# A change to a kernel

A Trainium2 kernel in raw Bass. Each change is traced through the code before it is run; then its result is given, and at the end why.

## The inputs

From the reference program:

~~~python
D_MODEL = 1024
BATCH = 1
SEQ = 1024
DEPTH = 2
N_MIXERS = 2
PLE_DIM = 256
ROPE_THETA = 10000.0
NORM_EPS = 1e-6
Q_BLOCK = 128
MLA_HEADS = 8
MLA_Q_RANK = 256
MLA_KV_RANK = 256
MLA_NOPE_DIM = 128
MLA_ROPE_DIM = 64
MLA_V_DIM = 128
MLA_WIDTH = MLA_HEADS * MLA_V_DIM
MLA_SPLITS = [MLA_Q_RANK, MLA_Q_RANK + MLA_KV_RANK, MLA_Q_RANK + MLA_KV_RANK + MLA_ROPE_DIM]
MLA_IN = MLA_Q_RANK + MLA_KV_RANK + MLA_ROPE_DIM + MLA_WIDTH
DSA_HEADS = 8
DSA_KV_HEADS = 2
DSA_HEAD_DIM = 128
DSA_WIDTH = DSA_HEADS * DSA_HEAD_DIM
IDX_HEADS = 8
IDX_DIM = 64
TOPK_MAX = 256
DSA_SIZES = [DSA_WIDTH, DSA_KV_HEADS * DSA_HEAD_DIM, DSA_KV_HEADS * DSA_HEAD_DIM,
             IDX_HEADS * IDX_DIM, IDX_DIM, IDX_HEADS, DSA_WIDTH]
DSA_SPLITS = [int(v) for v in np.cumsum(DSA_SIZES)[:-1]]
DSA_IN = int(sum(DSA_SIZES))
N_MLA_LAYERS = (DEPTH + 1) // 2
N_DSA_LAYERS = DEPTH // 2
kernel_name = "hybrid_mla_dsa_gated_ple"
_drawn_inputs = setup_inputs
def setup_inputs(seed: int = 0) -> dict:
    key = jax.random.key(seed)
    ks = jax.random.split(key, 20)
    def w(k, shape, fan_in):
        return jax.random.normal(k, shape, jnp.float32) * (fan_in ** -0.5)
    def gain(k, shape):
        return 1.0 + 0.02 * jax.random.normal(k, shape, jnp.float32)
    x = jax.random.normal(ks[0], (BATCH, SEQ, D_MODEL), jnp.float32)
    p = jax.random.normal(ks[1], (DEPTH, BATCH, SEQ, PLE_DIM), jnp.float32)
    offset = jax.random.randint(ks[2], (BATCH, 1), 0, 1024, dtype=jnp.int32)
    positions = jnp.arange(SEQ, dtype=jnp.int32)[None, :] + offset
    return {
        "x": x,
        "p": p,
        "positions": positions,
        "norm_in": gain(ks[3], (DEPTH, D_MODEL)),
        "mla_w_in": w(ks[4], (N_MLA_LAYERS, D_MODEL, MLA_IN), D_MODEL),
        "mla_q_norm": gain(ks[5], (N_MLA_LAYERS, MLA_Q_RANK)),
        "mla_kv_norm": gain(ks[6], (N_MLA_LAYERS, MLA_KV_RANK)),
        "mla_w_uq": w(ks[7], (N_MLA_LAYERS, MLA_Q_RANK, MLA_HEADS * (MLA_NOPE_DIM + MLA_ROPE_DIM)), MLA_Q_RANK),
        "mla_w_uk": w(ks[8], (N_MLA_LAYERS, MLA_KV_RANK, MLA_HEADS, MLA_NOPE_DIM), MLA_KV_RANK),
        "mla_w_uv": w(ks[9], (N_MLA_LAYERS, MLA_KV_RANK, MLA_HEADS, MLA_V_DIM), MLA_KV_RANK),
        "mla_w_out": w(ks[10], (N_MLA_LAYERS, MLA_WIDTH, D_MODEL), MLA_WIDTH),
        "dsa_w_in": w(ks[11], (N_DSA_LAYERS, D_MODEL, DSA_IN), D_MODEL),
        "dsa_w_out": w(ks[12], (N_DSA_LAYERS, DSA_WIDTH, D_MODEL), DSA_WIDTH),
        "ple_w_proj": w(ks[13], (DEPTH, PLE_DIM, D_MODEL), PLE_DIM),
        "ple_norm": gain(ks[14], (DEPTH, D_MODEL)),
        "ple_w_gate": w(ks[15], (DEPTH, D_MODEL, D_MODEL), D_MODEL),
        "final_norm": gain(ks[16], (D_MODEL,)),
    }
def setup_inputs(seed=0):
    import zlib
    import numpy as np
    out = dict(_drawn_inputs(seed))
    spreads = {}
    factors = {'norm_in': 8.0,
     'mla_q_norm': 8.0,
     'mla_kv_norm': 8.0,
     'ple_norm': 78.048,
     'final_norm': 23.399}
    for name, (base, spread) in spreads.items():
        noise = np.random.default_rng([zlib.crc32(name.encode()), seed]).standard_normal(out[name].shape)
        drawn = base * np.exp(spread * noise) if base else spread * noise
        out[name] = __import__('jax').numpy.asarray(drawn.astype(out[name].dtype))
    for name, factor in factors.items():
        out[name] = (out[name] * factor).astype(out[name].dtype)
    return out
~~~

## The kernel

This version passes the check below. Parts that the changes do not touch are left out, as marked.

~~~python
from contextlib import ExitStack
import numpy as np
import concourse.bass as bass
from concourse import mybir
ALU = mybir.AluOpType
ACT = mybir.ActivationFunctionType
F32 = mybir.dt.float32
F32R = mybir.dt.float32r
U32 = mybir.dt.uint32
I32 = mybir.dt.int32
AX_X = mybir.AxisListType.X
P = 128
S = 1024
D = 1024
T = S // P
KD = D // P
CW = 512
HEADS = 8
RANK = 256
NOPE, ROPE_D = 128, 64
# ... lines 21 to 30 left out
PLE = 256
EPS = 1e-6
# ... lines 33 to 38 left out
ACT_TILES = [5, 6, 7]
# ... lines 40 to 47 left out
FIRST_AT = {3: 0, 4: 1, 5: 2, 6: 3, 7: 4}
# ... lines 49 to 66 left out
CHUNKS = [(lay, i) + c for lay in (0, 1) for i, c in enumerate(SEQ[lay])]
# ... lines 68 to 79 left out
def plan():
    steps, now = [], {n: 0 for n in DMA_SEMS + PLAIN_SEMS}
    bank_free = {b: [] for b in range(8)}
# ... lines 83 to 85 left out
    def add(kind, incs=None, ring=None, jobs=0, freed=None, wide=False, **kw):
        s = Step()
        s.kind, s.before = kind, dict(now)
        for n, k in (incs or {}).items():
            now[n] += k * (16 if n in DMA_SEMS else 1)
        s.after = dict(now)
        s.n = dict(kw)
        s.banks, s.free = [], []
        for j in range(jobs):
            if wide:
                first = (ring_at[ring] + 1) // 2 * 2 % 4
                ring_at[ring] = first + 2
                first += 4 if ring == "B" else 0
                banks = [first, first + 1]
            else:
                banks = [ring_at[ring] % 4 + (4 if ring == "B" else 0)]
                ring_at[ring] += 1
            need = {}
            for b in banks:
                for n, v in bank_free[b]:
                    need[n] = max(need.get(n, 0), v)
            s.banks.append(banks[0])
            s.free.append(sorted(need.items()))
            for b in banks:
                bank_free[b] = [(n, s.before[n] + j + 1) for n in freed]
        steps.append(s)
        return s
    def w(chunk, d, shared=False):
        lay, i, name, src, c0, n, buf = chunk
# ... lines 115 to 154 left out
    def split4(src, slot, ready, cols=CW, **kw):
# ... lines 156 to 159 left out
    def next_chunk(lay, i):
        at = [c[:2] for c in CHUNKS].index((lay, i)) + 1
# ... lines 162 to 165 left out
        s.banks, s.free = [wo_banks[t]], [[]]
# ... lines 167 to 170 left out
        bank_free[s.banks[0]] = [("xadd", now["xadd"] + t + 1)]
        wo_banks[t] = s.banks[0]
    def og_early(lay, t, more=False):
# ... lines 174 to 204 left out
    def z_chunk(lay, i, base, prefetch=True, extra=None):
# ... lines 206 to 219 left out
    def rope_job(lay, i, job, slot, extra_inc=None, **kw):
# ... lines 221 to 256 left out
    c_job(4, ring="B", group=None, parts=x_parts[1], tok=second_sums)
# ... lines 258 to 277 left out
        elif k in (4, 5):
# ... lines 279 to 341 left out
    z_chunk(0, 3, CW, prefetch=False, extra=z0_extra)
    att = {"n": 0}
    order = [6, 7, 0, 1, 4, 5, 2, 3]
    def s_step(lay, h, qb, q_ready, first=False, z_done=None, masks=0):
# ... lines 346 to 349 left out
        return dict(lay=lay, ps=n % 3, qb=qb, bank=s.banks[0], nb=s.after["nb"])
    def e_step(args):
        return add("E", {"ex": 1, "pn": 1}, **args).after["pn"]
    def t_step(lay, h, qb, pn, ps):
        jobs = qb // 4 + 1
# ... lines 355 to 436 left out
    def tail(lay, wo0, last_gain, pa_reader):
# ... lines 438 to 446 left out
        def xin(t, j):
            return add("xin", {"xin%d" % (n[0] % 2): 1}, lay=lay, t=t, j=j, slot=n[0] % 2,
                       wait_add=(now["xadd"] - 1) if n[0] >= 2 else None, rows_free=rows_free,
                       x2=now["x2_st"])
        p_at = {}
        def p_load(k):
            if k < 2 * T:
                slot = k % 2
                p_at[k] = add("p_load", {"p_ld%d" % slot: 1}, lay=lay, t=k % T, slot=slot,
                              reader=read_by["pst%d" % slot]).after["p_ld%d" % slot]
        for j in range(2):
            prev = None
            for t in range(T):
# ... lines 460 to 470 left out
                s = proj(lay, wo0 + j, t, ["xadd"], {"xadd": 1}, slot=slot, xin=x.after["xin%d" % slot], j=j, begun=begun,
                         heads=[d for d in range(KD) if begun is None or d not in begun_heads(lay, t)])
                if j == 1:
                    if prev:
                        norm_b(prev[0], 0, prev[1])
                    a = norm_a(t, 0, ("xadd", s.after["xadd"]), g1)
# ... lines 477 to 482 left out
        for j in range(2):
            prev = None
            for t in range(T):
                p_load(n + 1)
                if next_chunk(lay, gj + j):
                    w(next_chunk(lay, gj + j), t)
                    if j == 1:
                        w(next_chunk(1, 0), t)
                pslot = n % 2
                pt = add("p_split", {"hi": 1, "lo": 1}, lay=lay, t=t, slot=pslot, p_ld=p_at[n],
                         pp_done=now["b_full"])
# ... lines 494 to 500 stand in the diff
                    norm_b(last_rows[0], 0, last_rows[1])
                n += 1
                if j == 1 and lay == 0:
                    if prev:
                        norm_b(prev[0], 0, prev[1])
                    add("save_x", {"x2_st": 1}, t=t, ready=q.after["xadd"])
                    a = norm_a(t, 0, ("xadd", q.after["xadd"]), g2)
                    prev = (t, a.after["xn"])
                if j == 0 and t == T - 1 and lay == 1:
                    add("half_final", {"sq": 1, "grown": 1}, ready=q.after["xadd"], gain=g2)
                if j == 1 and lay == 1:
# ... lines 512 to 517 stand in the diff
            add("store_out", {"out_st": 2}, t=T - 1, fin=fin)
        read_by["G"] = ("xn", now["xn"])
        return prev
    cs = add("cs_load", {"cs_ld": 1}, pn=now["b_full"])
    last_rows = tail(0, 4, "in1", ("lo", now["lo"]))
    turn = [0]
    def next_ring():
        turn[0] += 1
        return "BA"[turn[0] % 2]
    def idx_scores(t, heads):
        keys = (t + 1) * P
        for h in heads:
            add("idx", {"b_full": 1, "relu": 1, "sc": 1}, ring=next_ring(), jobs=1, freed=["relu"],
# ... lines 531 to 535 left out
    def qi_job(t, ring="A"):
        rot[t] = rope_job(1, 1, t, t % 2, cs=cs.after["cs_ld"], stack_read=stack_read.get(t - 2), ring=ring,
                          x2=now["x2_st"]).after["rot"]
    def qi_split(t, ring="B"):
        ld = "qi_ld%d" % (t % 2)
        s = add("qi_split", {"b_full": 1, "hi": 1, "lo": 1, ld: 4}, ring=ring, jobs=1, freed=["lo"], slot=t % 2, rot=rot[t])
        stack_read[t] = s.after["hi"]
        qi_ready[t] = s.after[ld]
    def kv_job(t, ring="A"):
        slot = t % 2
        rope_job(1, 2, t, slot, extra_inc={"st%d" % slot: 1, "vcopy": 1}, st_before=now["st%d" % slot], ring=ring)
    def kv_weights(*rows):
        for d in rows:
# ... lines 549 to 579 left out
    def search_begin():
        if bits:
            first = not now["cand"]
            st = add("bit", {"cand": 1 if first else 0, "tally": len(ACT_TILES)}, bit=bits.pop(0), first=first)
# ... lines 584 to 597 left out
    for i in (3, 4):
        for t in range(T):
            ahead(next_chunk(1, i), t)
            slot = t % 2
            st = search_begin()
# ... lines 603 to 650 left out
    z_chunk(1, 6, CW, prefetch=False, extra=z_extra)
# ... lines 652 to 725 left out
    tail(1, 7, "final", ("lo", now["lo"]))
    return steps, now
def build(nc, x, x_t, in_cols, p, positions, norm_in, w_in0, q_norm, kv_norm, w_uq, w_uk, w_uv, w_out0, w_in1, w_out1,
# ... lines 729 to 732 left out
    gains = {"in0": norm_in[0:1, :], "in1": norm_in[1:2, :], "ple0": ple_norm[0:1, :], "ple1": ple_norm[1:2, :],
             "final": final_norm}
    with ExitStack() as ctx:
# ... lines 736 to 738 left out
        ring = [sb("ring_hi", 2 * KD * CW, F32R), sb("ring_lo", 2 * KD * CW, F32R)]
        kpe = [sb("kpe_hi", S, F32R), sb("kpe_lo", S, F32R)]
        head_w = [sb("head_w_hi", 1024, F32R), sb("head_w_lo", 1024, F32R)]
        p_t = [sb("p_t_hi", PLE, F32R), sb("p_t_lo", PLE, F32R)]
        ones_r = sb("ones_r", P, F32R)
        gcol = sb("gcol", KD)
        xr = sb("xr", T * D)
        raw = sb("raw", RAW_SLOTS * CW)
        p0 = sb("p0", 1024)
        p1 = sb("p1", 1024)
# ... lines 749 to 753 left out
        small = sb("small", 128)
        pos_i = sb("pos_i", T, I32)
        frq = sb("frq", NFREQ)
        wis = sb("wis", T * IDX_HEADS)
        bits_u = sb("bits_u", 6 * SPREAD, U32)
        psum = ctx.enter_context(nc.psum_tensor("psum", [P, 8 * CW], F32))
        sem = {n: ctx.enter_context(nc.semaphore(n)) for n in DMA_SEMS + PLAIN_SEMS}
        z_dram = [nc.dram_tensor("z_scratch%d" % l, [D, S], F32, kind="Internal").ap() for l in range(2)]
        x2_dram = nc.dram_tensor("x2_scratch", [S, D], F32, kind="Internal").ap()
        q_dram = nc.dram_tensor("q_scratch", [S, D], F32, kind="Internal").ap()
        kv_dram = nc.dram_tensor("kv_scratch", [S, CW], F32, kind="Internal").ap()
        pe_dram = nc.dram_tensor("pe_scratch", [P, HEADS, S], F32, kind="Internal").ap()
        cs_dram = nc.dram_tensor("cs_scratch", [P, 1024], F32, kind="Internal").ap()
        ms = small[:, 0:8]
        mean = small[:, 8:16]
# ... lines 769 to 774 stand in the diff
        posf = small[:, 40:48]
        nb, sm, ri = small[:, 51:54], small[:, 54:57], small[:, 57:60]
        cnt = small[:, 64:64 + SPREAD]
        need = small[:, 72:72 + SPREAD]
        most = small[:, 88:88 + SPREAD]
        u_bits, u_mask, u_cand, u_inc, u_minus, u_next = (bits_u[:, k * SPREAD:(k + 1) * SPREAD] for k in range(6))
        rows = [p0, p1, cs]
        def stack_at(t):
            return p1[:] if t % 2 == 0 else xr[:, 2 * D:3 * D]
        def turned_at(t):
            return t2[:] if t % 2 == 0 else xr[:, 3 * D:4 * D]
        def bank(b, n=CW):
            return psum[:, b * CW:b * CW + n]
# ... lines 788 to 791 left out
        def landing(g):
            if g in FIRST_AT:
                at = FIRST_AT[g] + 1 if FIRST_AT[g] == 4 else FIRST_AT[g]
                return (cs, gz, t2)[at // 2][:, at % 2 * CW:(at % 2 + 1) * CW]
            return raw[:, g % RAW_SLOTS * CW:(g % RAW_SLOTS + 1) * CW]
        def x_at(d, half):
            return xr[:, d * S + half * CW:d * S + (half + 1) * CW]
        def sq_acc(half):
            return p0[:, half * CW:(half + 1) * CW]
        def sq_slot(half, d):
            k = half * (KD - 1) + d - 1
            return p1[:, k % 2 * CW:(k % 2 + 1) * CW]
        def key_rows(job):
            return xr[:, (4 + job) * D + CW:(5 + job) * D]
        def low_keys(job):
            at = CW + job * 4 * ROPE_D
            return p0[:, at:at + 4 * ROPE_D].rearrange("p (t c) -> p t c", t=4)
        def rs_row(half):
            return xr[:, half * D + CW:(half + 1) * D]
        def w_at(part, buf, d, c0, n):
            if buf == SMALL:
                return head_w[part][:, d * P + c0:d * P + c0 + n]
            at = (buf * KD + d) * CW + c0
            return ring[part][:, at:at + n]
        CT0 = KD * CW
        PT0, V0, Q0, K0, PE0 = 0, 3072, 5120, 6144, 7168
        def pt_at(part, buf, kt, c0, n):
            at = PT0 + buf * 2048 + kt * 256 + c0
            return act[part][:, at:at + n]
        def pt_tiles(part, buf, qb, kt, kts):
            at = PT0 + buf * 2048 + kt * 256
            return act[part][:, at:at + kts * 256].rearrange("p (k c) -> p k c", c=256)[
# ... lines 824 to 826 left out
        def kT1(part, g, c0, n):
            at = (4 + c0 // CW) * S + g * CW + c0 % CW
            return act[part][:, at:at + n]
        def v1(part, g, c0, n):
            at = (6 + c0 // CW) * S + g * CW + c0 % CW
# ... lines 832 to 859 left out
        def side_at(t):
            at = 51 * P if t >= 5 else 59 * P
# ... lines 862 to 896 left out
        def scores_in(b, keys):
            at = b * CW + key_room(keys)
            return psum[:, at:at + keys]
        def keys_of(part, g, c0, n):
            if c0 // CW == (c0 + n - 1) // CW:
                return kT1(part, g, c0, n)
            at, turn = 4 * S + g * CW + c0, S - (CW - P)
# ... lines 904 to 906 left out
        def _(sp):
            for s in steps:
# ... lines 909 to 936 left out
                                         ).then_inc(sem["qi_ld%d" % n["slot"]], 16)
# ... lines 938 to 981 left out
                    sp.wait_ge(sem["b_full"], n["pn"])
                    sp.wait_ge(sem["cs_st"], 16)
                    sp.dma_start(cs[:], cs_dram).then_inc(sem["cs_ld"], 16)
                elif k == "z_last":
                    sp.wait_ge(sem["z_last"], 1)
                    sp.dma_start(z_dram[1][D - P:D, CW:2 * CW], late_gate()[0]).then_inc(sem["z_st1"], 16)
# ... lines 988 to 992 left out
                                 gate_rows(s)).then_inc(sem["z_st%d" % n["slot"]], 16)
                elif k == "proj" and n["name"] in ("q", "kv"):
# ... lines 995 to 1000 left out
                    sp.dma_start(dst, p1[:, n["slot"] * CW:(n["slot"] + 1) * CW]).then_inc(sem["st%d" % n["slot"]], 16)
# ... lines 1002 to 1006 left out
                    sp.dma_start(gz[:], z_dram[n["lay"]][h * P:(h + 1) * P, :]).then_inc(sem["z_ld"], 16)
                elif k == "xin":
                    sp.wait_ge(sem["b_full"], n["rows_free"])
                    if n["wait_add"] is not None:
                        sp.wait_ge(sem["xadd"], n["wait_add"])
# ... lines 1012 to 1016 left out
                                 src[t * P:(t + 1) * P, j * CW:(j + 1) * CW]).then_inc(sem["xin%d" % n["slot"]], 16)
# ... lines 1018 to 1022 left out
                                 ).then_inc(sem["p_ld%d" % n["slot"]], 16)
                elif k == "save_x":
                    sp.wait_ge(sem["xadd"], n["ready"])
                    t = n["t"]
                    sp.dma_start(x2_dram[t * P:(t + 1) * P, :], xr[:, t * D:(t + 1) * D]).then_inc(sem["x2_st"], 16)
# ... lines 1028 to 1042 left out
                elif k == "store_out" and n["t"] == T - 1:
                    t = n["t"]
                    sp.wait_ge(sem["fin_early"], 1)
                    sp.dma_start(out[t * P:(t + 1) * P, 0:CW], xr[:, t * D:t * D + CW]).then_inc(sem["out_st"], 16)
                    sp.wait_ge(sem["fin"], n["fin"])
                    sp.dma_start(out[t * P:(t + 1) * P, CW:D], xr[:, t * D + CW:(t + 1) * D]).then_inc(sem["out_st"], 16)
                elif k == "store_out":
                    sp.wait_ge(sem["fin"], n["fin"])
                    t = n["t"]
                    sp.dma_start(out[t * P:(t + 1) * P, :], xr[:, t * D:(t + 1) * D]).then_inc(sem["out_st"], 16)
            sp.wait_ge(sem["out_st"], total["out_st"])
        @block.gpsimd
        def _(pool):
            chain = [0]
            def linked(ins):
                chain[0] += 1
                ins.then_inc(sem["pool_chain"], 1)
                pool.wait_ge(sem["pool_chain"], chain[0])
            for s in steps:
# ... lines 1062 to 1103 left out
                elif k == "E":
                    row = rows[n["ps"]][:, 0:(n["qb"] + 1) * P]
                    pool.wait_ge(sem["ex"], s.after["ex"])
                    one_over = ri[:, n["ps"]:n["ps"] + 1]
                    linked(nc.gpsimd.tensor_tensor(one_over, sm[:, n["ps"]:n["ps"] + 1], minus_one, ALU.pow))
                    nc.gpsimd.tensor_scalar(row, row, one_over, 1.0, ALU.mult, ALU.mult).then_inc(sem["pn"], 1)
                elif k == "pool_mask":
                    pool.wait_ge(sem["found"], s.before["found"])
                    pool.wait_ge(sem["a_full"], n["a_full"])
                    nc.gpsimd.tensor_scalar(mask_at(n["t"]), score_at(n["t"]), -1.0, -NEG,
                                            ALU.add, ALU.mult).then_inc(sem["mask"], 1)
# ... lines 1115 to 1125 stand in the diff
                    c = 4 * n["half"]
                    pool.wait_ge(sem["tok_ms"], s.after["tok_ms"])
                    linked(nc.gpsimd.tensor_scalar(mean[:, c:c + 4], ms[:, c:c + 4], 1.0 / D, EPS, ALU.mult, ALU.add))
                    for t in range(c, c + 4, 2):
                        last = nc.gpsimd.tensor_tensor(rs[:, t:t + 2], mean[:, t:t + 2], minus_half, ALU.pow)
                    last.then_inc(sem["tok_rs"], 1)
                elif k == "proj" and n["name"] == "c":
                    c = 2 * n["slot"]
                    pool.wait_ge(sem["sq"], s.after["sq"])
                    linked(nc.gpsimd.tensor_scalar(lat_mean[:, c:c + 2], lat_ms[:, c:c + 2], 1.0 / RANK, EPS,
                                                   ALU.mult, ALU.add))
                    linked(nc.gpsimd.tensor_tensor(lat_rs[:, c:c + 2], lat_mean[:, c:c + 2], minus_half, ALU.pow))
                    t = n["job"]
                    nc.gpsimd.tensor_scalar(lat_rs[:, c:c + 2], lat_rs[:, c:c + 2], rs[:, t:t + 1], 1.0,
                                            ALU.mult, ALU.mult).then_inc(sem["rstd"], 1)
        @block.scalar
        def _(act_e):
            def split_hi(s, j, dst, src):
                act_e.wait_ge(sem["b_full"], s.before["b_full"] + j + 1)
                nc.scalar.activation(dst, src, ACT.Copy).then_inc(sem["hi"], 1)
            for s in steps:
                k, n = s.kind, s.n
                if k == "half_final":
# ... lines 1149 to 1158 stand in the diff
                    half = xr[:, t * D:t * D + CW]
                    nc.scalar.activation(half, half, ACT.Copy, scale=rs[:, t:t + 1]).then_inc(sem["fin_early"], 1)
                elif k in ("norm_a", "final"):
                    t = n["t"]
                    act_e.wait_ge(sem[n["ready"][0]] if k == "norm_a" else sem["xadd"],
                                  n["ready"][1] if k == "norm_a" else n["ready"])
                    dst = rows[n["slot"] if k == "norm_a" else 0]
                    nc.scalar.activation(dst[:], xr[:, t * D:(t + 1) * D], ACT.Square,
                                         accum_out=ms[:, t:t + 1]).then_inc(sem["sq"], 1)
# ... lines 1168 to 1173 left out
                elif k == "x_square":
                    d, half = n["d"], n["half"]
                    if d and s.before["xacc"] >= 2:
                        act_e.wait_ge(sem["xacc"], s.before["xacc"] - 1)
                    nc.scalar.activation(sq_slot(half, d) if d else sq_acc(half), x_at(d, half),
                                         ACT.Square).then_inc(sem["xsq"], 1)
                elif k == "dg":
                    act_e.wait_ge(sem["tok_rs"], 2)
                    for t in range(T):
# ... lines 1183 to 1185 left out
                elif k == "rb":
                    for j in range(2):
                        act_e.wait_ge(sem["b_full"], s.before["b_full"] + j + 1)
# ... lines 1189 to 1206 left out
                elif k == "qi_split":
                    ld = "qi_ld%d" % n["slot"]
                    if s.before[ld]:
                        act_e.wait_ge(sem[ld], s.before[ld])
# ... lines 1211 to 1217 left out
                    act_e.wait_ge(sem["b_full"], s.after["b_full"])
                    nc.scalar.activation(low_keys(n["job"]), in4(bank(s.banks[0]))[:, :, ROPE_D:2 * ROPE_D],
                                         ACT.Copy).then_inc(sem["k_low"], 1)
                elif k == "pe_split":
                    stored = "pe_st%d" % (n["t"] % 2)
                    if s.before[stored]:
                        act_e.wait_ge(sem[stored], s.before[stored])
                    act_e.wait_ge(sem["b_full"], s.after["b_full"])
                    nc.scalar.activation(turned_at(n["t"])[:, 0:CW].bitcast(F32R), bank(s.banks[0]), ACT.Copy,
                                         scale=MLA_SCALE).then_inc(sem["hi"], 1)
                elif k == "bit":
                    act_e.wait_ge(sem["cand"], s.after["cand"])
                    act_e.wait_ge(sem["lo"], s.before["lo"])
                    for t in ACT_TILES:
                        i = SEARCH.index(t)
                        if s.before["tally"] or t != ACT_TILES[0]:
                            act_e.wait_ge(sem["tally"], s.before["tally"] + ACT_TILES.index(t))
                        nc.scalar.activation(bank(6, (t + 1) * P), score_at(t), ACT.Sign,
                                             bias=u_cand.bitcast(F32)[:, i:i + 1], scale=-1.0,
                                             accum_out=cnt[:, i:i + 1]).then_inc(sem["tally"], 1)
                elif k == "silu_room":
                    act_e.wait_ge(sem["rot"], n["rot"])
                elif k == "sel":
# ... lines 1241 to 1245 left out
                    nc.scalar.activation(side_at(t), score_at(t), ACT.Sign, bias=u_cand.bitcast(F32)[:, i:i + 1],
                                         scale=-1.0, accum_out=cnt[:, i:i + 1]).then_inc(sem["sgn"], 1)
                elif k == "proj":
                    name, b = n["name"], s.banks[0]
                    if name == "z":
                        slot = n["slot"]
                        if n["lay"] == 0:
                            at = gz[:, slot * CW:(slot + 1) * CW]
                            act_e.wait_ge(sem["zr"], s.after["zr"])
                            nc.scalar.activation(at, at, ACT.Silu).then_inc(sem["zs"], 1)
                        else:
# ... lines 1257 to 1262 left out
                            if s.before["z_st%d" % slot]:
                                act_e.wait_ge(sem["z_st%d" % slot], s.before["z_st%d" % slot])
                            nc.scalar.activation(gate_rows(s), bank(b), ACT.Silu).then_inc(sem["zs"], 1)
                    elif name == "kiwi":
                        act_e.wait_ge(sem["a_full"], s.after["a_full"])
                        act_e.wait_ge(sem["xn"], s.before["xn"])
                        nc.scalar.activation(gz[:, n["slot"] * CW:(n["slot"] + 1) * CW], bank(b),
                                             ACT.Copy).then_inc(sem["fk"], 1)
                    elif name == "c":
# ... lines 1272 to 1275 left out
                        if t in (2, 3):
                            act_e.wait_ge(sem["sq"], 2 * (t - 1))
                        for r in range(2):
                            c = (t if t >= 2 else t + 2) * D + CW + r * RANK
                            nc.scalar.activation(xr[:, c:c + RANK], bank(b)[:, r * RANK:(r + 1) * RANK], ACT.Square,
                                                 scale=rs[:, t:t + 1],
                                                 accum_out=lat_ms[:, 2 * n["slot"] + r:2 * n["slot"] + r + 1]).then_inc(sem["sq"], 1)
                    elif name == "gate":
                        act_e.wait_ge(sem["a_full"], s.after["a_full"])
                        act_e.wait_ge(sem["xadd"], n["wait_add"])
                        nc.scalar.activation(p1[:, n["slot"] * CW:(n["slot"] + 1) * CW], bank(b),
                                             ACT.Sigmoid).then_inc(sem["sg"], 1)
                    elif name == "kv":
                        act_e.wait_ge(sem["a_full"], s.after["a_full"])
                        if n["st_before"]:
                            act_e.wait_ge(sem["st%d" % n["slot"]], n["st_before"])
                        c = n["slot"] * CW + 256
                        nc.scalar.activation(p1[:, c:c + 256], bank(b)[:, 256:512], ACT.Copy).then_inc(sem["vcopy"], 1)
                elif k == "p_split":
                    act_e.wait_ge(sem["p_ld%d" % n["slot"]], n["p_ld"])
                    act_e.wait_ge(sem["b_full"], n["pp_done"])
                    nc.scalar.activation(p_t[0][:], t2[:, n["slot"] * PLE:(n["slot"] + 1) * PLE],
                                         ACT.Copy).then_inc(sem["hi"], 1)
                elif k == "hproj":
                    b, j, name = s.banks[0], n["j"], n["name"]
                    at = {"q": Q0, "k": K0, "v": V0}[name]
                    act_e.wait_ge(sem["b_full"], s.after["b_full"])
# ... lines 1303 to 1307 left out
                    act_e.wait_ge(sem["b_full"], s.after["b_full"])
# ... lines 1309 to 1318 left out
                elif k == "E":
                    ps, keys = n["ps"], (n["qb"] + 1) * P
                    act_e.wait_ge(sem["nb"], n["nb"])
                    nc.scalar.activation(rows[ps][:, 0:keys], rows[ps][:, 0:keys], ACT.Exp, bias=nb[:, ps:ps + 1],
                                         scale=-1.0,
                                         accum_out=sm[:, ps:ps + 1]).then_inc(sem["ex"], 1)
# ... lines 1325 to 1331 left out
                    act_e.wait_ge(sem["b_full"], n["act_free"])
# ... lines 1333 to 1342 left out
        def _(dve):
            chain = [0]
            def linked(ins):
                chain[0] += 1
                ins.then_inc(sem["dve_chain"], 1)
                dve.wait_ge(sem["dve_chain"], chain[0])
            def split_lo(s, j, dst, src, hi):
                dve.wait_ge(sem["hi"], s.before["hi"] + j + 1)
                nc.vector.tensor_tensor(dst, src, hi.bitcast(F32), ALU.subtract).then_inc(sem["lo"], 1)
            def rotate(s, src, groups, half, c_ap, s_ap, dsts):
                pa = p0[:, 0:2 * groups * half].rearrange("p (g u e) -> p g u e", u=2, e=half)
                pb = src
                if s.before["rot"]:
                    dve.wait_ge(sem["rot"], s.before["rot"])
                nc.vector.tensor_tensor(pa, src, c_ap, ALU.mult)
                nc.vector.tensor_tensor(pb, src, s_ap, ALU.mult).then_inc(sem["rot_in"], 1)
# ... lines 1359 to 1371 left out
            for s in steps:
                k, n = s.kind, s.n
                if k == "x_split":
                    d, half = n["d"], n["half"]
                    dve.wait_ge(sem["hi"], s.after["hi"])
                    nc.vector.scalar_tensor_tensor(act_at(1, d, half * CW, CW), x_at(d, half), gcol[:, d:d + 1],
                                                   act_at(0, d, half * CW, CW).bitcast(F32),
                                                   ALU.mult, ALU.subtract).then_inc(sem["lo"], 1)
                elif k == "x_square" and n["d"]:
                    half, d = n["half"], n["d"]
                    dve.wait_ge(sem["xsq"], s.after["xsq"])
                    if s.before["xacc"]:
                        dve.wait_ge(sem["xacc"], s.before["xacc"])
# ... lines 1385 to 1387 left out
                    dve.wait_ge(sem["b_full"], s.after["b_full"])
                    nc.vector.tensor_copy(ms[:, c:c + 4], bank(s.banks[0], 4)).then_inc(sem["tok_ms"], 1)
                elif k == "dg":
                    dve.wait_ge(sem["dg_hi"], 1)
                    for t in range(T):
                        at = slice(t * P, (t + 1) * P)
# ... lines 1394 to 1396 left out
                elif k == "norm_a":
# ... lines 1398 to 1400 left out
                    nc.vector.scalar_tensor_tensor(rows[slot][:], xr[:, t * D:(t + 1) * D], rs[:, t:t + 1], gz[:],
                                                   ALU.mult, ALU.mult).then_inc(sem["xn"], 1)
# ... lines 1403 to 1413 left out
                elif k == "half_final":
                    dve.wait_ge(sem["sq"], s.after["sq"])
                    dve.wait_ge(sem["gain"], n["gain"])
                    half = xr[:, (T - 1) * D:(T - 1) * D + CW]
                    nc.vector.tensor_tensor(half, half, gz[:, 0:CW], ALU.mult).then_inc(sem["grown"], 1)
                elif k == "final":
# ... lines 1420 to 1424 left out
                    nc.vector.scalar_tensor_tensor(rw, rw, rs[:, t:t + 1], gz[:, c:D], ALU.mult, ALU.mult).then_inc(sem["fin"], 1)
# ... lines 1426 to 1432 left out
                elif k == "qi_split":
                    parts = qi_parts(n["slot"])
# ... lines 1435 to 1454 left out
                    dve.wait_ge(sem["b_full"], n["full"])
# ... lines 1456 to 1459 left out
                elif k == "pe_split":
                    both = turned_at(n["t"])
                    dve.wait_ge(sem["hi"], s.after["hi"])
                    nc.vector.scalar_tensor_tensor(both[:, CW:2 * CW].bitcast(F32R), bank(s.banks[0]), MLA_SCALE, both[:, 0:CW],
                                                   ALU.mult, ALU.subtract).then_inc(sem["lo"], 1)
                elif k == "proj":
                    name, b = n["name"], s.banks[0]
                    if name == "z" and n["lay"] == 0:
                        slot = n["slot"]
                        dve.wait_ge(sem["a_full"], s.after["a_full"])
                        if s.before["z_st%d" % slot]:
                            dve.wait_ge(sem["z_st%d" % slot], s.before["z_st%d" % slot])
                        nc.vector.tensor_tensor(gz[:, slot * CW:(slot + 1) * CW], bank(b), rs_row(n["half"]),
                                                ALU.mult).then_inc(sem["zr"], 1)
                    elif name == "kpe":
# ... lines 1475 to 1477 left out
                        nc.vector.tensor_tensor(key_rows(slot), bank(b), rs_row(n["half"]),
                                                ALU.mult).then_inc(sem["fk"], 1)
                    elif name in ("qi", "kv", "q"):
                        dve.wait_ge(sem["a_full"], s.after["a_full"])
                        slot, job = n["slot"], n["job"]
                        st = p1[:, slot * CW:(slot + 1) * CW]
# ... lines 1484 to 1491 left out
                        else:
# ... lines 1493 to 1495 left out
                            if n["st_before"]:
                                dve.wait_ge(sem["st%d" % slot], n["st_before"])
                            rotate(s, bank(b, g * HD).rearrange("p (g u e) -> p g u e", u=2, e=HALF), g, HALF,
                                   trig_tile(cos_all, job, 1, g), trig_tile(sin_all, job, 1, g),
                                   [st[:, 0:g * HD].rearrange("p (g u e) -> p g u e", u=2, e=HALF)])
                    elif name == "c":
                        dve.wait_ge(sem["rstd"], s.after["rstd"])
                        dve.wait_ge(sem["lat_ld"], 32)
                        for r in range(2):
                            c = n["job"] * D + r * RANK
                            last = nc.vector.scalar_tensor_tensor(
                                xr[:, c:c + RANK], bank(b)[:, r * RANK:(r + 1) * RANK],
                                lat_rs[:, 2 * n["slot"] + r:2 * n["slot"] + r + 1], t2[:, r * RANK:(r + 1) * RANK],
                                ALU.mult, ALU.mult)
                        last.then_inc(sem["xn"], 1)
                    elif name == "wo":
                        dve.wait_ge(sem["a_full"], s.after["a_full"])
                        dve.wait_ge(sem["xin%d" % n["slot"]], n["xin"])
                        c = n["job"] * D + n["j"] * CW
                        nc.vector.tensor_tensor(xr[:, c:c + CW], bank(b), p1[:, n["slot"] * CW:(n["slot"] + 1) * CW],
                                                ALU.add).then_inc(sem["xadd"], 1)
                elif k == "key_back":
                    b, job = s.banks[0], n["job"]
                    dve.wait_ge(sem["b_full"], s.after["b_full"])
# ... lines 1520 to 1525 left out
                    else:
                        nc.vector.tensor_scalar(
                            wis[:].rearrange("p (t h) -> p t h", h=IDX_HEADS)[:, 4 * job:4 * job + 4, :],
                            v[:, :, IDX_DIM:IDX_DIM + IDX_HEADS], W_IDX_SCALE, None, ALU.mult).then_inc(sem["widx"], 1)
                    dup = (p1, t2)[n["lay"]][:, job * CW:(job + 1) * CW].rearrange(
                        "p (t r u e) -> p t r u e", t=4, r=2, u=2)
                    rotate(s, v[:, :, 0:64].rearrange("p t (u e) -> p t u e", u=2), 4, 32,
                           trig_tiles(cos_all, 4 * job), trig_tiles(sin_all, 4 * job),
# ... lines 1534 to 1545 stand in the diff
                    b, j, name = s.banks[0], n["j"], n["name"]
                    at = {"q": Q0, "k": K0, "v": V0}[name]
                    if name == "q":
                        dve.wait_ge(sem["hi"], s.after["hi"])
                        nc.vector.scalar_tensor_tensor(region(1, at, j * CW, CW), bank(b), MLA_SCALE,
                                                       region(0, at, j * CW, CW).bitcast(F32),
                                                       ALU.mult, ALU.subtract).then_inc(sem["lo"], 1)
                    else:
                        split_lo(s, 0, region(1, at, j * CW, CW), bank(b), region(0, at, j * CW, CW))
                elif k == "idx":
                    t = n["t"]
                    dst = score_at(t)
                    dve.wait_ge(sem["widx"], s.before["widx"])
                    h, k = n["h"], s.before["sc"]
# ... lines 1560 to 1566 left out
                    if h == 0:
                        nc.vector.tensor_scalar(dst, src, wcol, None, ALU.mult).then_inc(sem["sc"], 1)
                    else:
                        nc.vector.scalar_tensor_tensor(dst, src, wcol, dst, ALU.mult, ALU.add).then_inc(sem["sc"], 1)
# ... lines 1571 to 1574 left out
                elif k == "bit":
# ... lines 1576 to 1583 left out
                    for i, t in enumerate(SEARCH):
                        if t not in ACT_TILES:
                            linked(nc.vector.tensor_scalar(gz[:, 0:(t + 1) * P], score_at(t), cand[:, i:i + 1], 0.0,
                                                           ALU.is_lt, ALU.add, accum_out=cnt[:, i:i + 1]))
# ... lines 1588 to 1628 left out
                elif k == "sel":
# ... lines 1630 to 1633 left out
                    if s.before["found"]:
                        dve.wait_ge(sem["found"], s.before["found"])
# ... lines 1636 to 1642 left out
                elif k == "z_grown":
                    grown = late_gate()[1]
                    dve.wait_ge(sem["zs"], n["ready"])
# ... lines 1646 to 1650 left out
                elif k == "z_last":
                    gate, grown = late_gate()
                    dve.wait_ge(sem["z_grown"], 5)
                    nc.vector.tensor_tensor(gate, gate, grown, ALU.mult).then_inc(sem["z_last"], 1)
                elif k == "mask_first":
                    t = n["t"]
                    dve.wait_ge(sem["found"], s.before["found"])
                    linked(nc.vector.tensor_scalar(mask_first(t), score_at(t), -1.0, -NEG, ALU.add, ALU.mult))
                elif k == "mask":
                    t = n["t"]
                    dve.wait_ge(sem["found"], s.before["found"])
# ... lines 1662 to 1686 left out
                elif k == "T":
                    for j, b in enumerate(s.banks):
                        kts = min(4, n["qb"] + 1 - 4 * j)
                        parts = [pt_tiles(part, n["pbuf"], n["qb"], 4 * j, kts) for part in range(2)]
                        split_lo(s, j, parts[1], in4(bank(b, kts * P)), parts[0])
                elif k == "PV":
                    h, g = n["h"], n["g"]
                    dve.wait_ge(sem["b_full"], s.after["b_full"])
                    dve.wait_ge(sem["z_ld"], n["z_ld"])
                    dst = xr[:].rearrange("p (t c) -> p t c", c=D)[:, 2 * g:2 * g + 2, h * P:(h + 1) * P]
                    nc.vector.tensor_tensor(dst, in4(bank(s.banks[0], 256)), in4(gz[:, g * 256:(g + 1) * 256]),
                                            ALU.mult).then_inc(sem["og"], 1)
                elif k == "og_split":
                    t = n["t"]
                    for i, run in enumerate(OG_RUNS(n["heads"])):
                        a, b = run[0], run[-1] + 1
                        dve.wait_ge(sem["hi"], s.before["hi"] + i + 1)
# ... lines 1704 to 1710 left out
        def _(pe):
            def product(dst, lhs, rhs, start, stop):
                nc.tensor.matmul(dst, lhs(1), rhs(0), start=start, stop=False)
                nc.tensor.matmul(dst, lhs(0), rhs(1), start=False, stop=False)
                return nc.tensor.matmul(dst, lhs(0), rhs(0), start=False, stop=stop)
            def bank_free(s, j=0):
                for name, v in s.free[j]:
                    pe.wait_ge(sem[name], v)
# ... lines 1719 to 1726 left out
                last.then_inc(sem["b_full"], 1)
# ... lines 1728 to 1730 left out
            for s in steps:
# ... lines 1732 to 1739 left out
                        last.then_inc(sem["b_full"], 1)
# ... lines 1741 to 1749 left out
                        last.then_inc(sem["b_full"], 1)
                elif k == "split4":
                    pe.wait_ge(sem[n["ready"][0]], n["ready"][1])
# ... lines 1753 to 1760 left out
                    last.then_inc(sem["b_full"], 1)
# ... lines 1762 to 1767 left out
                    last.then_inc(sem["b_full"], 1)
# ... lines 1769 to 1774 left out
                    last.then_inc(sem["b_full"], 1)
# ... lines 1776 to 1784 left out
                    last.then_inc(sem["b_full"], 1)
# ... lines 1786 to 1791 left out
                    last.then_inc(sem["b_full"], 1)
                elif k == "wo_head":
                    pe.wait_ge(sem["lo"], n["ready"])
# ... lines 1795 to 1799 left out
                elif k == "proj":
                    name, b, buf = n["name"], s.banks[0], n["buf"]
                    if name == "c" and n["group"]:
                        if n["job"]:
                            continue
                        for d in range(KD):
                            pe.wait_ge(sem["lo"], n["parts"][d])
# ... lines 1807 to 1809 left out
                            for one_of in n["group"]:
                                if d == 0:
                                    bank_free(one_of)
                                t = one_of.n["job"]
                                last = product(bank(one_of.banks[0]), lambda part: act_at(part, d, t * P, P),
# ... lines 1815 to 1818 left out
                    bank_free(s)
                    if not n["parts"]:
                        pe.wait_ge(sem["lo"], n["act"])
                    if n["half"] is not None:
                        half, m = n["half"], n["job"] % 4 if name == "z" else 0
                        for d in range(KD):
# ... lines 1825 to 1830 left out
                            last = product(bank(b), lambda part: w_at(part, buf, d, m * P, P),
                                           lambda part: act_at(part, d, half * CW, CW), d == 0, d == KD - 1)
                    elif name == "wo":
                        t = n["job"]
                        for d in n["heads"]:
                            pe.wait_ge(sem[n["w_ready"][d][0]], n["w_ready"][d][1])
                            last = product(bank(b), lambda part: act_at(part, d, t * P, P),
                                           lambda part: w_at(part, buf, d, 0, CW),
                                           n["begun"] is None and d == n["heads"][0], d == n["heads"][-1])
                    else:
                        t = n["job"]
                        for d in range(KD):
                            pe.wait_ge(sem[n["w_ready"][d][0]], n["w_ready"][d][1])
                            if n["parts"]:
                                pe.wait_ge(sem["lo"], n["parts"][d])
                                if d == KD - 2:
                                    token_sums(n["tok"])
                            last = product(bank(b), lambda part: act_at(part, d, t * P, P),
                                           lambda part: w_at(part, buf, d, 0, CW), d == 0, d == KD - 1)
                    last.then_inc(sem["a_full"], 1)
                elif k == "pp":
                    pe.wait_ge(sem["lo"], n["ready"])
# ... lines 1853 to 1862 stand in the diff
                    pe.wait_ge(sem["lo"], n["c_ready"])
                    bank_free(s)
                    if name in ("q", "k"):
                        off, step, lat = {"q": (0, 128, 0), "k": (512, 128, 2)}[name]
                        for r in range(2):
                            last = product(bank(b), lambda part: head_w[part][:, off + r * step:off + r * step + P],
                                           lambda part: ring[part][:, CT0 + (lat + r) * S + j * CW:CT0 + (lat + r) * S + (j + 1) * CW],
                                           r == 0, r == 1)
                    else:
                        for i in range(2):
                            kt = 2 * j + i
                            for r in range(2):
                                last = product(bank(b)[:, i * 256:(i + 1) * 256],
                                               lambda part: ring[part][:, CT0 + (2 + r) * S + kt * P:CT0 + (2 + r) * S + (kt + 1) * P],
                                               lambda part: p_t[part][:] if r == 0 else head_w[part][:, 768:1024],
                                               r == 0, r == 1)
                    last.then_inc(sem["b_full"], 1)
                elif k == "idx":
# ... lines 1881 to 1883 left out
                    bank_free(s)
# ... lines 1885 to 1889 left out
                    last.then_inc(sem["b_full"], 1)
                elif k == "S":
                    lay, qb = n["lay"], n["qb"]
                    pe.wait_ge(sem["lo"], n["q_ready"])
                    bank_free(s)
                    keys = (qb + 1) * P
                    for c0, cn in key_spans(keys):
                        dst = scores_in(s.banks[0], keys)[:, c0:c0 + cn]
                        if lay == 0:
                            product(dst, lambda part: region(part, Q0, qb * P, P),
# ... lines 1900 to 1920 left out
                        last.then_inc(sem["b_full"], 1)
                elif k == "PV":
                    g, lay = n["g"], n["lay"]
                    pe.wait_ge(sem["lo"], n["ready"])
# ... lines 1925 to 1932 left out
                    last.then_inc(sem["b_full"], 1)
# ... lines 1934 to 1955 left out
~~~

## The check

Each version is built for the chip and then run in the instruction-level simulator with its race detector on. The run must end, and the outputs must be finite and agree with the reference within bounds. A version can fail by a data race, a semaphore race, a deadlock, NaN or inf, wrong values, a read of memory that it has not written, or a refusal by the build. The simulator fills memory that was never written with NaN and refuses most reads of bytes that still belong to an earlier tile.

## Change 1, to the kernel above

~~~diff
--- before.py
+++ after.py
@@ -494,7 +494,8 @@
                 read_by["pst%d" % pslot] = ("lo", pt.after["lo"])
                 s = proj(lay, gj + j, t, ["sg"], {"sg": 1}, slot=n % 2, j=j,
                          wait_add=now["xadd"] - 1)
-                q = add("pp", {"b_full": 1, "pp": 1, "xadd": 1}, ring="B", jobs=1, freed=["pp"],
+                parts = 2 if lay == 1 and j == 1 and t == T - 1 else 1
+                q = add("pp", {"b_full": parts, "pp": parts, "xadd": parts}, ring="B", jobs=1, freed=["pp"], parts=parts,
                         t=t, j=j, slot=n % 2, ready=pt.after["lo"], w_ready=ppw[j], sg=s.after["sg"])
                 read_by["headW" if j == 0 else "kpe"] = ("b_full", q.after["b_full"])
                 if n == 0:
@@ -512,6 +513,8 @@
                     if t:
                         add("store_out", {"out_st": 1}, t=t - 1, fin=fin)
                     early = {"fin_early": 1} if t == T - 1 else {}
+                    if t == T - 1:
+                        add("quarter_final", {"sq": 1}, ready=q.after["xadd"] - 1)
                     fin = add("final", dict(early, sq=1, rstd=1, fin=1), t=t, ready=q.after["xadd"],
                               gain=g2).after["fin"]
         if lay == 1:
@@ -769,6 +772,7 @@
         rs = small[:, 16:24]
         lat_ms, lat_mean, lat_rs = small[:, 96:104], small[:, 104:112], small[:, 112:120]
         half_ms, half_mean = small[:, 96:97], small[:, 97:98]
+        quarter_ms, quarter_mean = small[:, 98:99], small[:, 99:100]
         one = small[:, 120:121]
         minus_half = small[:, 36:38]
         minus_one = small[:, 38:39]
@@ -1115,11 +1119,14 @@
                 elif k == "half_final":
                     pool.wait_ge(sem["sq"], s.after["sq"])
                     linked(nc.gpsimd.tensor_scalar(half_mean, half_ms, 1.0 / D, EPS, ALU.mult, ALU.add))
+                elif k == "quarter_final":
+                    pool.wait_ge(sem["sq"], s.after["sq"])
+                    linked(nc.gpsimd.tensor_scalar(quarter_mean, quarter_ms, 1.0 / D, half_mean, ALU.mult, ALU.add))
                 elif k in ("norm_a", "final"):
                     t = n["t"]
                     pool.wait_ge(sem["sq"], s.after["sq"])
                     linked(nc.gpsimd.tensor_scalar(mean[:, t:t + 1], ms[:, t:t + 1], 1.0 / D,
-                                                   half_mean if k == "final" and t == T - 1 else EPS, ALU.mult, ALU.add))
+                                                   quarter_mean if k == "final" and t == T - 1 else EPS, ALU.mult, ALU.add))
                     nc.gpsimd.tensor_tensor(rs[:, t:t + 1], mean[:, t:t + 1], minus_half[:, 0:1],
                                             ALU.pow).then_inc(sem["rstd"], 1)
                 elif k == "tok":
@@ -1149,10 +1156,15 @@
                     act_e.wait_ge(sem["xadd"], n["ready"])
                     at = (T - 1) * D
                     nc.scalar.activation(rows[0][:, 0:CW], xr[:, at:at + CW], ACT.Square, accum_out=half_ms).then_inc(sem["sq"], 1)
+                elif k == "quarter_final":
+                    act_e.wait_ge(sem["xadd"], n["ready"])
+                    at = (T - 1) * D + CW
+                    nc.scalar.activation(rows[0][:, CW:CW + 256], xr[:, at:at + 256], ACT.Square,
+                                         accum_out=quarter_ms).then_inc(sem["sq"], 1)
                 elif k == "final" and n["t"] == T - 1:
                     t = n["t"]
                     act_e.wait_ge(sem["xadd"], n["ready"])
-                    nc.scalar.activation(rows[0][:, CW:D], xr[:, t * D + CW:(t + 1) * D], ACT.Square,
+                    nc.scalar.activation(rows[0][:, CW + 256:D], xr[:, t * D + CW + 256:(t + 1) * D], ACT.Square,
                                          accum_out=ms[:, t:t + 1]).then_inc(sem["sq"], 1)
                     act_e.wait_ge(sem["rstd"], s.after["rstd"])
                     act_e.wait_ge(sem["grown"], 1)
@@ -1534,12 +1546,14 @@
                            [dup[:, :, r] for r in range(2)])
                 elif k == "pp":
                     dve.wait_ge(sem["sg"], n["sg"])
-                    dve.wait_ge(sem["b_full"], s.after["b_full"])
-                    st = p1[:, n["slot"] * CW:(n["slot"] + 1) * CW]
-                    nc.vector.tensor_tensor(st, bank(s.banks[0]), st, ALU.mult).then_inc(sem["pp"], 1)
-                    dve.wait_ge(sem["pp"], s.after["pp"])
-                    c = n["t"] * D + n["j"] * CW
-                    nc.vector.tensor_tensor(xr[:, c:c + CW], xr[:, c:c + CW], st, ALU.add).then_inc(sem["xadd"], 1)
+                    w = CW // n["parts"]
+                    for i in range(n["parts"]):
+                        dve.wait_ge(sem["b_full"], s.before["b_full"] + i + 1)
+                        st = p1[:, n["slot"] * CW + i * w:n["slot"] * CW + (i + 1) * w]
+                        nc.vector.tensor_tensor(st, bank(s.banks[0])[:, i * w:(i + 1) * w], st, ALU.mult).then_inc(sem["pp"], 1)
+                        dve.wait_ge(sem["pp"], s.before["pp"] + i + 1)
+                        c = n["t"] * D + n["j"] * CW + i * w
+                        nc.vector.tensor_tensor(xr[:, c:c + w], xr[:, c:c + w], st, ALU.add).then_inc(sem["xadd"], 1)
                 elif k == "p_split":
                     split_lo(s, 0, p_t[1][:], t2[:, n["slot"] * PLE:(n["slot"] + 1) * PLE], p_t[0][:])
                 elif k == "hproj":
@@ -1853,10 +1867,12 @@
                     pe.wait_ge(sem["w"], n["w_ready"])
                     bank_free(s)
                     wp = head_w if n["j"] == 0 else kpe
-                    for r in range(2):
-                        last = product(bank(s.banks[0]), lambda part: p_t[part][:, r * P:(r + 1) * P],
-                                       lambda part: wp[part][:, r * CW:(r + 1) * CW], r == 0, r == 1)
-                    last.then_inc(sem["b_full"], 1)
+                    w = CW // n["parts"]
+                    for i in range(n["parts"]):
+                        for r in range(2):
+                            last = product(bank(s.banks[0])[:, i * w:(i + 1) * w], lambda part: p_t[part][:, r * P:(r + 1) * P],
+                                           lambda part: wp[part][:, r * CW + i * w:r * CW + (i + 1) * w], r == 0, r == 1)
+                        last.then_inc(sem["b_full"], 1)
                 elif k == "hproj":
                     b, j, name = s.banks[0], n["j"], n["name"]
                     pe.wait_ge(sem["w"], n["w_ready"])
~~~

### Trace

1. The diff, hunk by hunk.
- Plan, `pp`: `parts` is 2 for `lay == 1, j == 1, t == 7`, else 1. `b_full`, `pp` and `xadd` rise by `parts`. `jobs=1` stays, so one bank of ring B (4 to 7).
- Plan, `quarter_final`: a new step before the last `final`, `sq` +1, `ready=q.after["xadd"] - 1`.
- `quarter_ms`, `quarter_mean`: columns 98 and 99 of `small`.
- GpSimd: a new `quarter_final` branch. The last `final` takes `quarter_mean` in place of `half_mean`.
- ScalarE: a new Square over 256 columns with `accum_out=quarter_ms`. The last `final` Square shrinks to the remaining 256 columns.
- VectorE, `pp`: a loop over parts, with slices of width `w` of the bank, `p1` and `xr`.
- TensorE, `pp`: a loop over parts, one group of matmuls and one `b_full` increment per part, all in `s.banks[0]`.

2. Steps with `parts == 1`. Here `w = 512` and `i = 0`. The waits `s.before["b_full"] + 1` and `s.before["pp"] + 1` equal the old `s.after` values, and every slice spans 512 columns. These steps are unchanged.

3. Counts in the split step. Call the values before the step B (`b_full`), Q (`pp`) and X (`xadd`). The plan ends at B+2, Q+2, X+2. TensorE runs `last.then_inc(sem["b_full"], 1)` once per `i`, twice in all. VectorE increments `pp` and `xadd` once per `i`. Plan and engines agree.
The waits are `b_full` B+1 then B+2, and `pp` Q+1 then Q+2. `quarter_final` waits for `xadd` X+1 and `final` for X+2. Each is reached by one engine's own ordered increments, so there is no deadlock and no ambiguous count.
`bank_free[b]` becomes `("pp", Q+1)`, which frees the bank after the first half only. Does a later step take that bank? `tail(1, 7, ...)` is the last call in `plan`, and the printed steps after this `pp` are `store_out`, `quarter_final` and `final`, none with a ring. No later writer is printed.

4. TensorE writes in the split step, with `w = 256` and bank b. A bank is 512 fp32 columns, 2 KiB per partition.
- i = 0: six matmuls (`product` twice, three each) into columns 0 to 255 of bank b. The right operand is `wp[part][:, 0:256]` for r = 0 and `[:, 512:768]` for r = 1. Then `b_full` reaches B+1.
- i = 1: six matmuls into columns 256 to 511 of the same bank b, from `[:, 256:512]` and `[:, 768:1024]`. Then `b_full` reaches B+2.
`wp` is `kpe`, 1024 columns wide, so all slices are in range. The left operand has 128 columns, so every matmul writes all 128 partitions, that is all four quadrants.
Does `start=True` of the second group spoil the first? The Trainium skill, "PSUM — Partial Sum Buffer", states that a first matmul clears the written-bits of the whole bank and leaves the data. The first group has issued its last matmul by then and nothing accumulates onto it again. The values of both halves are sound as far as accumulation goes.

5. VectorE reads against those writes. For i = 0, VectorE waits `dve.wait_ge(sem["b_full"], s.before["b_full"] + i + 1)`, that is B+1, and runs `tensor_tensor(st, bank(s.banks[0])[:, 0:256], st, ALU.mult)`, reading bank b on 128 partitions.
What holds TensorE's i = 1 group back from bank b during that read? TensorE's waits in this step are `pe.wait_ge(sem["lo"], n["ready"])`, `pe.wait_ge(sem["w"], n["w_ready"])` and `bank_free(s)`. All three stand before the `for i` loop. Inside the loop there is no wait, in particular none on `pp` reaching Q+1.
What holds VectorE's read until the i = 1 group ends? Its waits are `sg` and `b_full` at B+1. The `sg` increment comes from the Sigmoid of the gate `proj`, which follows `a_full` from matmuls placed before this `pp` on TensorE. Neither wait depends on the i = 1 group.
So the read of columns 0 to 255 and the six writes of columns 256 to 511 are unordered in both directions. The bytes are disjoint. The same page of the Trainium skill states that two engines on one bank and quadrant at once raise a collision error, also when they touch disjoint columns, that colliding reads return wrong data, and that the guard has to be by bank and quadrant rather than by address. Both accesses cover all four quadrants of bank b. This is a PSUM bank conflict, and the missing order does not depend on the schedule.

6. VectorE, remaining accesses. `n` counts from a value set in lines left out, so the slot is written as s. `st` is `p1[:, 512s : 512s+256]` for i = 0 and the next 256 columns for i = 1, both written by the Sigmoid under the `sg` wait. The add reads `st` after `dve.wait_ge(sem["pp"], ...)`. `c = 7168 + 512 + 256i` gives `xr` columns 7680 to 7935 and 7936 to 8191, inside `T * D = 8192`. One PSUM input per instruction, output in SBUF: legal. The i = 1 read waits for B+2, after all writes to the bank.

7. ScalarE. `quarter_final` reads `xr[:, 7680:7936]` after `xadd` X+1, exactly the columns of the first add. The second add writes 7936 to 8191, disjoint SBUF bytes. `final` reads those after X+2. The scratch outputs are `p0[:, 512:768]` and `p0[:, 768:1024]`, disjoint from each other.
The neighbour before is `final` for t = 6, whose Square writes all of `rows[0]`. Is the new write ordered after it? The new wait is `xadd` X+1 from VectorE. On VectorE the `final` of t = 6 precedes this `pp`, and its waits are in lines 1420 to 1424, which are left out. No finding rests on them.

8. Columns 98 and 99. They lie inside `lat_ms = small[:, 96:104]`, which the `c` projection writes at `2 * slot + r` and GpSimd reads. Those steps come before both `tail` calls in the plan. `quarter_ms` is written by the new Square, which increments `sq`, and GpSimd reads it after `pool.wait_ge(sem["sq"], s.after["sq"])`. `quarter_mean` is written under `linked(...)`, which waits on `pool_chain` before the `final` branch reads it. `half_mean` was written under `linked` at j = 0, t = 7. All three operands are SBUF, as GpSimd requires. `sq` gains one planned and one issued increment.

9. Arithmetic. `half_mean = half_ms/D + EPS`, `quarter_mean = quarter_ms/D + half_mean`, `mean = ms/D + quarter_mean`. The columns 0 to 511, 512 to 767 and 768 to 1023 of the row are each summed once, with `EPS` added once. The statistic is right.

10. Weighing. Counts, shapes, first writes and the mean all close. No operand breaks a rule of its engine, so the build should go through. One fault stands: step 5, the VectorE read of the first half of bank b against TensorE's second group in the same bank, with no semaphore between them. The Trainium skill does not say how finely the race detector tracks PSUM, which leaves a chance that disjoint columns go unreported. The check counts a bank conflict as a data race, so the forecast is a failure by a data race in the last `pp` step.

Verdict before the run: it fails with a data race (chance of passing: 14 in 100).

### Result

The version failed with a data race.

~~~text
PsumBankConflict: PSUM bank conflict (core 0): DVE READ(psum) and the earlier PE WRITE(psum) both use PSUM bank 6, partitions 0-31, and nothing orders them: the earlier instruction is PE instruction #6816 and engine DVE is only synchronized with PE instructions through #6810.
Prior Instruction I-17000 :  PE Matmult out=[dt.float32@psum_set+3328:[[4096, 128], [1, 256]]] in=[dt.float32r@kpe_hi_set+768:[[1024, 128], [1, 256]], dt.float32r@p_t_hi_set+128:[[256, 128], [1, 128]]] start_tensor_calc=False stop_tensor_calc=True tile_size=(128, 128) tile_position=(0, 0)  update:S[b_full]++1
Current Instruction I-7416 : DVE TensorTensor wait:S[b_full]>=494 out=[dt.float32@p1_set+512:[[1024, 128], [1, 256]]] in=[dt.float32@psum_set+3072:[[4096, 128], [1, 256]], dt.float32@p1_set+512:[[1024, 128], [1, 256]]] op=AluOpType.mult  update:S[pp]++1
~~~

## Trying a fix

Step 5 found this fault. The DVE read at 3072 (bank 6, columns 0-255, `b_full` >= 494) is the first half; PE #6816 at 3328 ends the second group, while DVE is synchronized only through #6810. Each half needs its own bank, which keeps the overlap that a `pp` wait would remove.

~~~diff
--- before.py
+++ after.py
@@ -496,5 +496,5 @@
                          wait_add=now["xadd"] - 1)
                 parts = 2 if lay == 1 and j == 1 and t == T - 1 else 1
-                q = add("pp", {"b_full": parts, "pp": parts, "xadd": parts}, ring="B", jobs=1, freed=["pp"], parts=parts,
+                q = add("pp", {"b_full": parts, "pp": parts, "xadd": parts}, ring="B", jobs=parts, freed=["pp"], parts=parts,
                         t=t, j=j, slot=n % 2, ready=pt.after["lo"], w_ready=ppw[j], sg=s.after["sg"])
                 read_by["headW" if j == 0 else "kpe"] = ("b_full", q.after["b_full"])
@@ -1551,5 +1551,5 @@
                         dve.wait_ge(sem["b_full"], s.before["b_full"] + i + 1)
                         st = p1[:, n["slot"] * CW + i * w:n["slot"] * CW + (i + 1) * w]
-                        nc.vector.tensor_tensor(st, bank(s.banks[0])[:, i * w:(i + 1) * w], st, ALU.mult).then_inc(sem["pp"], 1)
+                        nc.vector.tensor_tensor(st, bank(s.banks[i], w), st, ALU.mult).then_inc(sem["pp"], 1)
                         dve.wait_ge(sem["pp"], s.before["pp"] + i + 1)
                         c = n["t"] * D + n["j"] * CW + i * w
@@ -1866,10 +1866,10 @@
                     pe.wait_ge(sem["lo"], n["ready"])
                     pe.wait_ge(sem["w"], n["w_ready"])
-                    bank_free(s)
                     wp = head_w if n["j"] == 0 else kpe
                     w = CW // n["parts"]
                     for i in range(n["parts"]):
+                        bank_free(s, i)
                         for r in range(2):
-                            last = product(bank(s.banks[0])[:, i * w:(i + 1) * w], lambda part: p_t[part][:, r * P:(r + 1) * P],
+                            last = product(bank(s.banks[i], w), lambda part: p_t[part][:, r * P:(r + 1) * P],
                                            lambda part: wp[part][:, r * CW + i * w:r * CW + (i + 1) * w], r == 0, r == 1)
                         last.then_inc(sem["b_full"], 1)
~~~

With `jobs=parts` the plan gives the split step banks 6 and 7 of ring B. `bank_free(s, i)` waits for each bank's last reader, and `freed` records Q+1 and Q+2, matching the two `pp` increments. Unsplit steps keep their bank and waits. The remaining risks are a left-out user of bank 7 that the plan does not track and the order around `quarter_final`, which likely rests on waits in lines 1420 to 1424. A pass is much the likelier outcome. Chance of passing: 89 in 100.

The patched version passed the check.

The run confirms that the patched version raises no report; it was not run on a chip. The patch cures the fault: each half has its own bank, so the second group may still run beside the first read. It gives up no part of the change and only takes a second bank of ring B for the last `pp` step. The per-bank `bank_free(s, i)` was not tested apart from the bank split.

## Why change 1 failed

The rule is in the Trainium skill, "PSUM — Partial Sum Buffer": two engines in one bank and quadrant at the same time collide even on disjoint columns; the run ends with status 1004 and colliding reads mostly return wrong data. On a chip the two would collide wherever they overlap in time, which the back-to-back groups make likely (not run). Before the change, `b_full` rose only after the bank's last matmul, which protected these lines.

The trace in hindsight. Step 5 decided it, and it holds: the message names the pair that it predicted. The doubt in step 10 is settled: the detector reports disjoint columns of one bank. Steps 6 and 7 noted left-out lines and rested no finding on them. The patched version keeps the `quarter_final` lines, so the open ordering of step 7 raises no report in the simulator; on a chip it is not run.

To carry over. When a matmul step is split into column parts so that VectorE or ScalarE can start on the first part early, check whether TensorE still writes the same PSUM bank and quadrant during that read. Disjoint columns do not separate the accesses; a bank per part, or a semaphore between the read and the remaining writes, does. The rule covers any two of TensorE, VectorE and ScalarE, reads and writes alike.
